# A change to a kernel

A Trainium2 kernel in Tile. Each change is traced through the code before it is run; then its result is given, and at the end why.

## The inputs

From the reference program:

~~~python
D_MODEL = 1024
BATCH = 1
SEQ = 1024
DEPTH = 1
D_MIX = D_MODEL
D_RWKV = D_MIX // 2
D_CONV = D_MIX - D_RWKV
HEAD_DIM = 64
N_RWKV_HEADS = D_RWKV // HEAD_DIM
N_CONV_GROUPS = D_CONV // HEAD_DIM
W_LORA = 32
A_LORA = 32
V_LORA = 32
G_LORA = 96
CONV_WIDTH = 31
FFN_CONV_WIDTH = 3
D_FF = 2816
GLU_COLS = 2 * D_CONV
RWKV_COLS = 3 * D_RWKV + W_LORA + A_LORA + G_LORA
COLS_FIRST = GLU_COLS + RWKV_COLS
COLS_REST = COLS_FIRST + V_LORA
RMS_EPS = 1e-6
LN_EPS = 1e-5
GN_EPS = 64e-5
kernel_name = "rwkv7_conformer_hymba_convffn_trunk"
_drawn_inputs = setup_inputs
def setup_inputs(seed: int = 0) -> dict:
    key = jax.random.key(seed)
    ks = iter(jax.random.split(key, 40))
    f32 = jnp.float32
    def nrm(shape, scale):
        return jax.random.normal(next(ks), shape, f32) * scale
    def unif(shape, lo, hi):
        return jax.random.uniform(next(ks), shape, f32, lo, hi)
    L, Lr = DEPTH, DEPTH - 1
    return {
        "x": nrm((BATCH, SEQ, D_MODEL), 1.0),
        "w_in_first": nrm((D_MODEL, COLS_FIRST), D_MODEL ** -0.5),
        "mu_first": unif((RWKV_COLS,), 0.0, 1.0),
        "w_in_rest": nrm((Lr, D_MODEL, COLS_REST), D_MODEL ** -0.5),
        "mu_rest": unif((Lr, RWKV_COLS + V_LORA), 0.0, 1.0),
        "vres_v0": nrm((Lr, D_RWKV), 0.5),
        "vres_up": nrm((Lr, V_LORA, D_RWKV), 0.1),
        "decay_w0": unif((L, D_RWKV), -6.0, 1.0),
        "decay_up": nrm((L, W_LORA, D_RWKV), 0.1),
        "iclr_a0": nrm((L, D_RWKV), 0.5),
        "iclr_up": nrm((L, A_LORA, D_RWKV), 0.1),
        "gate_up": nrm((L, G_LORA, D_RWKV), G_LORA ** -0.5),
        "k_k": 0.85 + nrm((L, D_RWKV), 0.05),
        "k_a": 1.0 + nrm((L, D_RWKV), 0.05),
        "r_k": nrm((L, N_RWKV_HEADS, HEAD_DIM), 0.1),
        "lnx_g": 1.0 + nrm((L, D_RWKV), 0.05),
        "lnx_b": nrm((L, D_RWKV), 0.01),
        "cconv_w": nrm((L, CONV_WIDTH, D_CONV), CONV_WIDTH ** -0.5),
        "cconv_b": nrm((L, D_CONV), 0.01),
        "cln_g": 1.0 + nrm((L, D_CONV), 0.05),
        "cln_b": nrm((L, D_CONV), 0.01),
        "w_out": nrm((L, D_MIX, D_MODEL), D_MIX ** -0.5),
        "norm_pre_mix": 1.0 + nrm((L, D_MODEL), 0.05),
        "norm_post_mix": 1.0 + nrm((L, D_MODEL), 0.05),
        "norm_pre_ffn": 1.0 + nrm((L, D_MODEL), 0.05),
        "norm_post_ffn": 1.0 + nrm((L, D_MODEL), 0.05),
        "ffn_up": nrm((L, D_MODEL, 2 * D_FF), D_MODEL ** -0.5),
        "ffn_conv_w": nrm((L, FFN_CONV_WIDTH, 2 * D_FF), FFN_CONV_WIDTH ** -0.5),
        "ffn_conv_b": nrm((L, 2 * D_FF), 0.01),
        "ffn_down": nrm((L, D_FF, D_MODEL), D_FF ** -0.5),
    }
def setup_inputs(seed=0):
    import zlib
    import numpy as np
    out = dict(_drawn_inputs(seed))
    spreads = {}
    factors = {'decay_up': 3.732, 'lnx_b': 8.0, 'cconv_b': 4.803, 'cln_b': 8.0, 'ffn_conv_b': 7.022}
    for name, (base, spread) in spreads.items():
        noise = np.random.default_rng([zlib.crc32(name.encode()), seed]).standard_normal(out[name].shape)
        drawn = base * np.exp(spread * noise) if base else spread * noise
        out[name] = __import__('jax').numpy.asarray(drawn.astype(out[name].dtype))
    for name, factor in factors.items():
        out[name] = (out[name] * factor).astype(out[name].dtype)
    return out
~~~

## The kernel

This version passes the check below. Parts that the changes do not touch are left out, as marked.

~~~python
import math
from contextlib import ExitStack, contextmanager
from itertools import cycle
from types import SimpleNamespace
import numpy as np
import concourse.bacc as bacc
import concourse.bass as bass
import concourse.mybir as mybir
import concourse.tile as tile
from concourse.bass_utils import run_bass_kernel_spmd
F32 = mybir.dt.float32
F32R = mybir.dt.float32r
BF16 = mybir.dt.bfloat16
AF = mybir.ActivationFunctionType
ALU = mybir.AluOpType
AX = mybir.AxisListType
PSUM = bass.MemoryType.PSUM
DRAM = bass.MemoryType.DRAM
P = 128
SEQ = 1024
D = 1024
KT = D // P
HALF = 512
QUARTER = 256
CH = 64
NCH = QUARTER // CH
NH = 8
D_RWKV = 512
D_CONV = 512
W_LORA = 32
A_LORA = 32
G_LORA = 96
CONV_W = 31
D_FF = 2816
FT = D_FF // P
HT = FT // 2
GLU = 2 * D_CONV
RMS_EPS = 1e-6
LN_EPS = 1e-5
GN_EPS = 64e-5
HELD = 5
DECAY = math.exp(-0.5)
BUFS = {"v": 2, "gd": 1, "pt": 6, "kk": 1, "l8": 5, "ca": 6, "ck": 6, "r": 2,
        "mixr": 1, "co": 4, "po": 1, "c": 4, "t2": 2}
EARLY, KEPT = 12, 8
JOINT = 10
PLAIN = FT - JOINT
PRIO = {"first": -1000, "top": 100000, "rwkv": 1000, "norm": 200000, "conv": 300000, "proj": 400000}
PARAMS = [
# ... lines 50 to 52 left out
    ("pre_mix", 8), ("pre_ffn", 8), ("cw", 4 * CONV_W),
    ("fw", 3 * 2 * FT), ("fb", 2 * FT),
]
POFF = {}
# ... lines 57 to 60 left out
NPAR = _o
CONSTS = [("ident", 128), ("blk", 128), ("mask", 65), ("scan", 256)]
COFF = {}
# ... lines 64 to 67 left out
NCONST = _o
def constants():
    c = np.zeros((P, NCONST), np.float32)
    def put(name, v):
        c[:, COFF[name][0]:COFF[name][1]] = v
    i = np.arange(P)
    put("ident", np.eye(P))
    put("blk", (i[:, None] // 64) == (i[None, :] // 64))
    put("mask", (i[:, None] % CH) <= np.arange(-1, CH)[None, :])
    put("scan", (np.arange(QUARTER) % CH != 0)[None, :])
    return c
class Trunk:
    def __init__(self, ctx, tc, a):
        self.ctx, self.tc, self.nc, self.a = ctx, tc, tc.nc, a
        self.at = dict(PRIO)
        self.n = 0
        self.low_pool = True
    def nm(self, s):
        self.n += 1
        return f"{s}_{self.n}"
    @contextmanager
    def stream(self, name):
        old, self.tc.cur_priority = self.tc.cur_priority, self.at[name]
        yield
        self.at[name], self.tc.cur_priority = self.tc.cur_priority, old
    def bank(self, tag="pb"):
        return self.psum.tile([P, 512], F32, tag=tag, bufs=self.banks[tag], name=self.nm(tag))
    def tl(self, tag, shape, dt=F32):
        return self.mix.tile(shape, dt, tag=tag, bufs=BUFS[tag], name=self.nm(tag))
    def par(self, name, j, n=P):
        c = POFF[name] + j
        return self.params[:n, c:c + 1]
    def con(self, name):
        return self.const[:, COFF[name][0]:COFF[name][1]]
    def mm(self, out, lhsT, rhs, start=True, stop=True, skip=False):
        return self.nc.tensor.matmul(out, lhsT, rhs, start=start, stop=stop, skip_group_check=skip)
    def after(self, i, first):
        self.tc.add_manual_dep(
            i.ins, first.ins.name,
            mybir.DependencyInfo(mybir.DependencyClass.NoSync, mybir.DependencyReason.DATA),
            reason="the bank's first matmul clears it")
    def chain(self, ins):
        for a, b in zip(ins, ins[1:]):
            self.after(b, a)
    def transpose(self, out, in_, n=P):
        self.nc.tensor.transpose(out, in_, self.con("ident")[:n, :n])
    def rstd(self, out, ssum, scale, eps, tag="var"):
        n = out.shape[1]
        v = self.small.tile([P, 8], F32, tag=tag, bufs=2, name=self.nm("var"))
        self.nc.vector.tensor_scalar(v[:, :n], ssum, scale, eps, ALU.mult, ALU.add)
        self.nc.gpsimd.tensor_tensor(out, v[:, :n], self.mhalf[:, :n], ALU.pow)
    def split(self, hi, lo, src, pool=False):
        eng = self.nc.gpsimd if pool else self.nc.vector
        return self.nc.scalar.copy(hi, src), eng.tensor_tensor(lo, src, hi.bitcast(F32), ALU.subtract)
    def weight(self, src, shape, home=None, held=None, kept=None):
        with self.tc.high_priority():
            raw = (self.f2p.tile(shape, F32, tag="f2", name=self.nm("wr")) if held is self.hp else
                   self.wp.tile(shape, F32, tag="wr", bufs=3, name=self.nm("wr")))
# ... lines 126 to 128 left out
            elif home:
                hi, lo = (home[0].tile(shape, F32R, tag=t, bufs=BUFS[t], name=self.nm("wm")) for t in home[1:])
            else:
                hi, lo = (self.wp.tile(shape, F32R, tag=t, bufs=2, name=self.nm(t)) for t in ("wh", "wl"))
# ... lines 133 to 140 left out
    def setup(self):
        nc, tc, ctx, a = self.nc, self.tc, self.ctx, self.a
        pool = lambda name, **kw: ctx.enter_context(tc.tile_pool(name=name, bufs=1, **kw))
        self.cp = pool("const")
        self.small = ctx.enter_context(tc.tile_pool(name="small", bufs=4))
        self.wp = ctx.enter_context(tc.tile_pool(name="wp", bufs=1))
        self.hp = ctx.enter_context(tc.tile_pool(name="hp", bufs=2 * KT))
        self.dp = pool("dram", space=DRAM)
        self.rowp = pool("rowp")
        self.psum = pool("psum", space=PSUM)
        cp = self.cp
        self.params = cp.tile([P, NPAR], F32, name="params")
        self.const = cp.tile([P, NCONST], F32, name="const")
# ... lines 154 to 157 left out
        self.mhalf = cp.tile([P, 8], F32, name="mhalf")
        nc.gpsimd.memset(self.mhalf, -0.5)
        self.mixd = self.dp.tile([SEQ, D], F32, name="mixd")
        self.early = self.dp.tile([EARLY, P, HALF], F32, name="early")
        self.x1d = self.dp.tile([SEQ, D], F32, name="x1d")
        self.ssq = cp.tile([P, 8, 4], F32, name="ssq")
        self.lows = self.dp.tile([22, 2, P, 4, P], F32, name="lows")
        self.sums = self.dp.tile([4, HT, P, 512], F32, name="sums")
        self.plain = self.dp.tile([PLAIN, P, HALF], F32, name="plain")
        self.usums = self.dp.tile([4, P, 512], F32, name="usums")
        self.ecarry = cp.tile([P, 2, EARLY, 2], F32, name="ecarry")
    def setup_mixer(self, ctx):
        nc, tc, a = self.nc, self.tc, self.a
        pool = lambda name, bufs=1: ctx.enter_context(tc.tile_pool(name=name, bufs=bufs))
        cp = pool("mconst")
        self.mix = pool("mix")
        self.banks = {"pb": 2, "pc": 1, "pe": 2}
        self.xs = [self.psum.tile([P, 512], F32, name=f"xs{g}") for g in range(2)]
        self.wa = cp.tile([P, HALF], F32, name="wa")
        self.dw = cp.tile([P, 16 + 1024], F32, name="dw")
        nc.gpsimd.memset(self.dw[0:64, 528:1040], 0.0)
        self.Y = self.psum.tile([P, 512], F32, name="Y")
        self.lora = cp.tile([G_LORA, D_RWKV], F32, name="lora")
        nc.sync.dma_start(self.lora, a["lora"][:G_LORA, 2])
        self.lw = cp.tile([96, 2, D_RWKV], F32R, name="lw")
        for e in range(2):
            raw = self.wp.tile([P, D_RWKV], F32, tag="wr", bufs=3, name=self.nm("wr"))
            nc.sync.dma_start(raw, a["lora"][:, e])
            nc.scalar.copy(self.lw[:, e], raw[0:96])
            low = self.lw[64:96, e]
            nc.gpsimd.tensor_tensor(low, raw[64:96], low.bitcast(F32), ALU.subtract)
        self.lx = cp.tile([96, 2, QUARTER], F32R, name="lx")
        n = POFF["k_k"]
        self.omu = cp.tile([P, n], F32, name="omu")
        nc.vector.tensor_scalar(self.omu, self.params[:, :n], -1.0, 1.0, ALU.mult, ALU.add)
        self.hw0 = cp.tile([P, 8], F32, name="hw0")
        nc.vector.tensor_scalar(self.hw0, self.params[:, POFF["w0"]:POFF["w0"] + 8], 0.5, None, ALU.mult)
        self.ka = cp.tile([P, 8], F32, name="ka")
        ka = self.params[:, POFF["k_a"]:POFF["k_a"] + 4]
        nc.vector.tensor_scalar(self.ka[:, 0:4], ka, 0.5, None, ALU.mult)
        nc.vector.tensor_scalar(self.ka[:, 4:8], ka, -0.5, 1.0, ALU.mult, ALU.add)
        cw = self.params[:, POFF["cw"]:POFF["cw"] + 4 * CONV_W]
        nc.vector.tensor_scalar(cw, cw, 0.5, None, ALU.mult)
        self.carry = cp.tile([P, n], F32, name="carry")
        self.ccarry = cp.tile([P, 4, CONV_W - 1], F32, name="ccarry")
    def channels(self, rows, gname, hs, toks, tags=("pn",), diags=None):
        nc = self.nc
        n = len(rows) * P
# ... lines 206 to 222 left out
    def pair(self, what, pool):
        return tuple(pool.tile([P, HALF], F32R, tag="h", name=self.nm(what)) for _ in range(2))
    def pairs(self, what, pool=None):
        return [self.pair(what, pool or self.hp) for _ in range(KT)]
    def load_rows(self, h, rows):
        for t, row in enumerate(rows):
            rs = slice(h * HALF + t * P, h * HALF + (t + 1) * P)
            for j in range(2):
                self.nc.sync.dma_start(row[j], self.a["x"][rs, j * 512:(j + 1) * 512])
    def norm_rows(self, rows):
        nc = self.nc
        for t, row in enumerate(rows):
            ss = self.small.tile([P, 4], F32, tag="ss", name=self.nm("ss"))
            if t % 2:
                bs = self.small.tile([P, 4, 6], F32, tag="gn", bufs=3, name=self.nm("bs"))[:, 0:2]
# ... lines 238 to 248 left out
            nc.vector.tensor_scalar(row[1], row[1], ss[:, 3:4], None, ALU.mult)
    def project(self, src, m, hs, halves=False, kept=None):
        ps = self.bank()
        low = lambda j: kept and (kept[0], self.lows[kept[1], j, :, :, :m])
        if halves:
            ws = [self.weight(src[j], [P, 4, m], kept=low(j)) for j in range(2)]
            for ts in (slice(0, 256), slice(256, 512)):
                for k in range(KT):
                    (wh, wl), (hi, lo) = ws[k // 4], hs[k]
                    self.mm(ps[:m, ts], wh[:, k % 4], hi[:, ts], start=k == 0, stop=False)
                    self.mm(ps[:m, ts], wh[:, k % 4], lo[:, ts], start=False, stop=False)
                    self.mm(ps[:m, ts], wl[:, k % 4], hi[:, ts], start=False, stop=k == KT - 1)
            return ps
        for j in range(2):
            wh, wl = self.weight(src[j], [P, 4, m], kept=low(j))
            for kk in range(4):
                hi, lo = hs[4 * j + kk]
                first, last = j == 0 and kk == 0, j == 1 and kk == 3
                self.mm(ps[:m], wh[:, kk], hi, start=first, stop=False)
                self.mm(ps[:m], wh[:, kk], lo, start=False, stop=False)
                self.mm(ps[:m], wl[:, kk], hi, start=False, stop=last)
        return ps
    def shift(self, ps, out, mu, h, n=P):
        nc = self.nc
        m = self.params[:n, mu:mu + 1]
        with self.tc.high_priority():
            nc.scalar.activation(out, ps[:n], AF.Copy, scale=self.omu[:n, mu:mu + 1])
            if h == 1:
                nc.vector.scalar_tensor_tensor(
                    out[:, 0:1], self.carry[:n, mu:mu + 1], m, out[:, 0:1], ALU.mult, ALU.add)
            else:
                nc.vector.tensor_copy(self.carry[:n, mu:mu + 1], ps[:n, HALF - 1:HALF])
            nc.vector.scalar_tensor_tensor(
                out[:, 1:], ps[:n, :HALF - 1], m, out[:, 1:], ALU.mult, ALU.add)
    def wa_in(self, h, hs, st):
        nc = self.nc
        ps = self.project(self.a["w_wa"], 64, hs, kept=(h, 21))
        wa = self.wa[0:64]
        self.shift(ps, wa, POFF["mu_wa"], h, 64)
        nc.scalar.activation(wa[:W_LORA], wa[:W_LORA], AF.Tanh)
        st["wa"] = wa
    def gate_in(self, h, hs, st):
        nc = self.nc
        ps = self.project(self.a["w_g"], G_LORA, hs, kept=(h, 20))
        g = self.tl("gd", [G_LORA, HALF])
        self.shift(ps, g, POFF["mu_g"], h, G_LORA)
        nc.scalar.activation(g, g, AF.Tanh, scale=0.5)
        nc.vector.tensor_scalar(g, g, 0.5, 0.5, ALU.mult, ALU.add)
        st["g"] = g
    def rkv_in(self, h, hs, st, name):
        name, pp = name
        j = "rkv".index(name)
        if name == "v":
            t = self.tl("v", [P, 2, HALF])
        else:
            t = self.row("row", 4).rearrange("p (l t) -> p l t", l=2)
        for l in range(2):
            i = 4 * j + 2 * pp + l
            ps = self.project(self.a["w_in"][i], P, hs, h == 0 and name == "k" and pp == l == 0, (h, i))
            self.shift(ps, t[:, l], POFF["mu_r"] + i, h)
        st[name, pp] = t
# ... lines 310 to 329 left out
    def conv(self, st, i):
        nc = self.nc
        c, co, acc = st["c", i], self.tl("co", [P, HALF]), self.bank("pc")
        st["co", i] = co
        w = lambda j: self.par("cw", i * CONV_W + j)
        nc.scalar.activation(acc, c[:, :HALF], AF.Identity, scale=w(0), bias=self.par("cb", i))
        for j in range(1, CONV_W):
            out = co if j == CONV_W - 1 else acc
            nc.vector.scalar_tensor_tensor(out, c[:, j:j + HALF], w(j), acc, ALU.mult, ALU.add)
    def conv_norm(self, st):
        nc = self.nc
        co = [st["co", i] for i in range(4)]
        for t in range(4):
            sl = slice(t * P, (t + 1) * P)
            ps = self.bank("pc")
            for i in range(4):
                self.transpose(ps[:, i * P:(i + 1) * P], co[i][:, sl])
            bs = self.small.tile([P, 6], F32, tag="cs", name=self.nm("bs"))
            nc.vector.bn_stats(bs, ps)
            mv = self.small.tile([P, 4], F32, tag="cs", name=self.nm("mv"))
            nc.vector.bn_aggr(mv[:, 0:2], bs)
            self.rstd(mv[:, 2:3], mv[:, 1:2], 1.0, LN_EPS, "cv")
            xn = self.tl("t2", [P, D_CONV])
            nc.vector.tensor_scalar(xn, ps, mv[:, 0:1], mv[:, 2:3], ALU.subtract, ALU.mult)
            ps = self.bank("pc")
            for i in range(4):
                self.transpose(ps[:, i * P:(i + 1) * P], xn[:, i * P:(i + 1) * P])
            for i in range(4):
                st["normed"] = nc.scalar.activation(co[i][:, sl], ps[:, i * P:(i + 1) * P], AF.Silu,
                                     bias=self.par("cln_b", i), scale=self.par("cln_g", i))
    def elementwise(self, w):
# ... lines 361 to 367 left out
        w.GE = self.small.tile([P, NCH, NH], F32, tag="GE", bufs=2, name=self.nm("GE"))
# ... lines 369 to 385 left out
        for pp in range(2):
# ... lines 387 to 410 left out
            gd = self.small.tile([P, 2 * NCH], F32, tag="gd", bufs=4, name=self.nm("gd"))
# ... lines 412 to 430 left out
    def scores(self, w, j):
        nc = self.nc
        AR, BK = w.AR, w.BK
# ... lines 434 to 437 left out
        for c in (2 * j, 2 * j + 1):
            CA = self.tl("ca", [P, NH, CH])
# ... lines 440 to 449 left out
    def keys(self, w):
# ... lines 451 to 455 left out
        for c in range(NCH):
# ... lines 457 to 459 left out
            CK = self.tl("ck", [P, NH, CH])
# ... lines 461 to 468 left out
    def bonus(self, w):
        nc = self.nc
        for pp in range(2):
            bo = self.bank("pe")
            b = w.bon[pp]
            self.mm(bo, self.con("blk"), b.rearrange("p l t -> p (l t)"))
            nc.vector.tensor_tensor(b, bo.rearrange("p (l t) -> p l t", l=2),
                                    w.st["v", pp][:, :, w.off:w.off + QUARTER], ALU.mult)
    def inverses(self, w):
# ... lines 478 to 487 left out
        for j in range(1, 15):
            n = 15 - j
            tmp = self.small.tile([P, 56], F32, tag="sub", bufs=1, name=self.nm("sub"))
# ... lines 491 to 494 left out
    def merge(self, w):
# ... lines 496 to 508 left out
        ps = self.bank("pe")
        U = NCH * NH
# ... lines 511 to 536 left out
        def second(c, ps, tm, u):
            return self.mm(ps[0:32, u * 32:(u + 1) * 32], tm[:, u], RT[32:64, 8 * c + u, 32:64])
        def done(c, ps):
            us = slice(8 * c, 8 * c + 8)
            nc.scalar.copy(RT[0:32, us, 32:64], heads(ps[0:32, 0:256]))
            if c % 2:
                cs = slice(c - 1, c + 1)
                for hd in range(2):
                    w.merged = nc.scalar.copy(lv[64:128, hd, :, cs], w.AR[64 * hd:64 * hd + 64, :, cs, 0])
# ... lines 546 to 564 left out
    def values(self, w, c):
        R = w.R[c]
        for g in range(2):
            ps = self.xs[g][0:64, 256:512]
            for l in range(2):
                self.transpose(ps[:, l * P:(l + 1) * P],
                               w.st["v", g][:, l, w.off + c * CH:w.off + (c + 1) * CH])
            self.nc.scalar.copy(R[0:64, 4 * g:4 * g + 4], ps.rearrange("p (h t) -> p h t", h=4))
    def recurrence(self, w, c, mixr, last):
# ... lines 574 to 587 left out
        XG = []
        for g, gs in enumerate(groups):
            x = self.small.tile([P, 4, CH], F32, tag="XG", bufs=2, name=self.nm("XG"))
# ... lines 591 to 615 left out
    def finish(self, w, j, mixr):
# ... lines 617 to 621 left out
        s = self.small.tile([P, 3, 4, 2], F32, tag="gn", name=self.nm("gn"), bufs=3)
# ... lines 623 to 631 left out
        ps, gp = self.bank("pe"), self.bank("pe")
# ... lines 633 to 645 left out
    def w_out(self, h, mixr, co, behind=None):
        nc = self.nc
        if h == 0:
            acts = self.pairs("m")
        else:
            acts = []
            for _ in range(2):
                two = [self.tl("l8", [P, 4, HALF], F32R) for _ in range(2)]
                acts += [tuple(b[:, k] for b in two) for k in range(4)]
        with ExitStack() as gate:
            if behind is not None:
                gate.enter_context(self.tc.issue_after(behind.ins))
            for k in range(KT):
                self.split(*acts[k], mixr[:, k] if k < 4 else co[k - 4])
        def evac(ch, pss, post):
            for b, ps in enumerate(pss):
                o = self.tl("t2", [P, 512])
                with self.tc.high_priority():
                    nc.vector.tensor_tensor(
                        o.rearrange("p (t c) -> p t c", t=2), ps.rearrange("p (t c) -> p t c", t=2),
                        post.unsqueeze(1).broadcast_to([P, 2, 256]), ALU.mult)
                    for t in range(2):
                        tt = 4 * h + 2 * b + t
                        c = slice(t * 256, (t + 1) * 256)
                        nc.scalar.activation(ps[:, c], ps[:, c], AF.Square, accum_out=self.ssq[:, tt, ch:ch + 1])
                r = h * HALF + b * 256
                nc.sync.dma_start(
                    self.mixd[r:r + 256, ch * 256:(ch + 1) * 256].rearrange("(t p) c -> p t c", t=2),
                    o.rearrange("p (t c) -> p t c", t=2))
        for ch in range(4):
            post = self.tl("po", [P, 256])
            nc.sync.dma_start(post, self.a["post_mix"][:, ch * 256:(ch + 1) * 256].broadcast_to([P, 256]))
            pss = self.xs if ch == 1 else [self.bank("pe" if h and ch == 2 else "pb") for _ in range(2)]
            for k2 in range(KT // 2):
                wh, wl = self.weight(self.a["w_out"][ch, k2], [P, 2, 256], (self.mix, "ca", "ck") if h else None)
                for t in range(4):
                    for kk in range(2):
                        k = 2 * k2 + kk
                        hi, lo = acts[k]
                        s = slice(t * P, (t + 1) * P)
                        out = pss[t // 2][:, (t % 2) * 256:(t % 2 + 1) * 256]
                        start = k == 0 and t % 2 == 0
                        i = self.mm(out, hi[:, s], wh[:, kk], start=start, stop=False, skip=True)
                        if start:
                            first = i
                        elif k == 0 and kk == 0:
                            self.after(i, first)
                        self.mm(out, hi[:, s], wl[:, kk], start=False, stop=False, skip=True)
                        self.mm(out, lo[:, s], wh[:, kk], start=False, stop=k == KT - 1, skip=True)
            evac(ch, pss, post)
    def setup_ffn(self, ctx):
        nc, tc = self.nc, self.tc
        pool = lambda name, bufs=1: ctx.enter_context(tc.tile_pool(name=name, bufs=bufs))
        cp = pool("fconst")
        self.turn = cycle([lambda: self.xs[0], lambda: self.xs[1]]
                          + [lambda t=t: Trunk.bank(self, t) for t in ("pe", "pe", "pb", "pb")])
        self.bank = lambda tag="pb": self.Y if tag == "pn2" else Trunk.bank(self, "pc") if tag == "pn" else next(self.turn)()
        self.nrowp = pool("nrowp")
        self.ap = pool("actp", 2 * (FT - KT) - KEPT)
        self.h1p = pool("h1p", 2 * KT)
        self.tp = pool("tp", 8)
        self.f2p = pool("f2p", 6)
        self.post_ffn = cp.tile([P, D], F32, name="post_ffn")
        nc.sync.dma_start(self.post_ffn, self.a["post_ffn"].broadcast_to([P, D]))
        self.fcarry = cp.tile([P, 2, FT, 2], F32, name="fcarry")
        self.fss = cp.tile([P, 8, 2], F32, name="fss")
    def row(self, tag, n):
        return (self.rowp if tag == "row" else self.nrowp).tile([P, D], F32, tag=tag, bufs=n, name=self.nm(tag))
    def norm_ffn(self, h, row, piece, hs, ahead=2, tags=("pn",), dg=None, pool=None):
# ... lines 715 to 717 left out
        def channels(tp):
            if not tp:
                hs.extend(self.pairs("f", pool))
            ts = slice(2 * tp, 2 * tp + 2)
            self.channels(rows[ts], "pre_ffn", hs, slice(tp * 256, (tp + 1) * 256), tags, diags[ts] or None)
        r = self.small.tile([P, 8], F32, tag="nr", bufs=1, name=self.nm("nr"))
        sf = self.small.tile([P, 4, 4], F32, tag="sf", bufs=1, name=self.nm("sf"))
        nc.vector.tensor_reduce(r[:, 0:4], self.ssq[:, 4 * h:4 * h + 4], AX.X, ALU.add)
        self.rstd(r[:, 4:8], r[:, 0:4], 1.0 / D, RMS_EPS)
        for t in range(4):
# ... lines 728 to 743 left out
            else:
                nc.vector.tensor_scalar(dg[:, t], self.con("ident"), s[:, 3:4], None, ALU.mult)
                diags.append(dg[:, t])
            rows.append((x[:, :512], x[:, 512:]))
            yield
        channels(1)
    def taps(self, h, i, br, ps, acc):
        nc = self.nc
        ch = br * FT + i
        carry = (self.ecarry if i < EARLY else self.fcarry)[:, br, i]
        w = lambda j: self.par("fw", j * 2 * FT + ch)
        with self.tc.high_priority():
            nc.scalar.activation(acc, ps, AF.Identity, scale=w(2), bias=self.par("fb", ch))
            if h == 0:
                nc.scalar.copy(carry, ps[:, HALF - 2:])
            else:
                for c, k, j in ((0, 1, 1), (0, 0, 0), (1, 1, 0)):
                    a = acc[:, c:c + 1]
                    nc.scalar.activation(a, carry[:, k:k + 1], AF.Identity, scale=w(j), bias=a)
            for j in (1, 0):
                o = 2 - j
                nc.vector.scalar_tensor_tensor(acc[:, o:], ps[:, :HALF - o], w(j), acc[:, o:], ALU.mult, ALU.add)
    def ffn_pair(self, h, hs, i, temp, out=None):
        nc = self.nc
        accs = []
        for br in range(2):
            ps = self.project(self.a["ffn_up"][br * FT + i], P, hs)
            accs.append(temp())
            self.taps(h, i, br, ps, accs[br])
        nc.scalar.activation(accs[0], accs[0], AF.Gelu_apprx_tanh)
        out = accs[0] if out is None else out
        self.gated = nc.vector.tensor_tensor(out, accs[0], accs[1], ALU.mult)
        return out
    def beside(self, *parts):
        with ExitStack() as gate:
            for mark in (self.gated, self.low, self.load):
                gate.enter_context(self.tc.issue_after(mark.ins))
            for p in parts:
                next(p, None)
    def four(self, ps, w, hs, start, stop):
        wh, wl = w
        for k, (hi, lo) in enumerate(hs):
            self.mm(ps, wh[:, k], hi, start=start and k == 0, stop=False, skip=True)
            self.mm(ps, wh[:, k], lo, start=False, stop=False, skip=True)
            self.mm(ps, wl[:, k], hi, start=False, stop=stop and k == 3, skip=True)
    def gates(self, hs, acts, firsts, side):
        nc = self.nc
        old = []
        def second(i, ps, act):
            self.four(ps, self.weight(self.a["ffn_up"][i, 1], [P, 4, P]), hs[4:], False, True)
            self.taps(0, i, 0, ps, act)
            self.gated = nc.scalar.activation(act, act, AF.Gelu_apprx_tanh)
        for n, i in enumerate(range(PLAIN, FT)):
            ps = self.bank()
            self.four(ps, self.weight(self.a["ffn_up"][i, 0], [P, 4, P]), hs[:4], True, True)
            with self.tc.high_priority():
                nc.vector.tensor_copy(firsts[n], ps)
            old.append((i, ps, acts[n]))
            if n >= 3:
                second(*old.pop(0))
# ... lines 804 to 807 left out
    def act_sums(self, h0, h1, S):
        nc = self.nc
        f = lambda t: t.bitcast(F32)
        add = lambda o, x, y: nc.vector.tensor_tensor(o, x, y, ALU.add)
        sub = lambda o, x, y: nc.vector.tensor_tensor(o, x, y, ALU.subtract)
        def pair(n, hi, lo, src):
            self.split(hi, lo, src)
            S[n].append((hi, lo))
        for k in range(4):
            a11, a12, a21, a22 = h0[k], h0[4 + k], h1[k], h1[4 + k]
            two = [p.tile([P, D], F32R, tag=t, bufs=4, name=self.nm("s")) for p, t in ((self.nrowp, "nrow"), (self.rowp, "row"))]
            x, y, z = (self.f2p.tile([P, HALF], F32, tag="f2", name=self.nm("r")) for _ in range(3))
            whole = lambda out, a: add(out, f(a[0]), f(a[1]))
            whole(z, a11)
            whole(x, a21)
            sub(z, z, x)
            pair(3, *a11, z)
            whole(y, a22)
            add(x, x, y)
            pair(1, two[0][:, :512], two[0][:, 512:], x)
            yield
            sub(y, y, z)
            pair(2, two[1][:, :512], two[1][:, 512:], y)
            whole(z, a12)
            sub(z, z, y)
            pair(4, *a12, z)
            yield
    def shared(self, i, S, A22, act0, act1, raws):
        nc = self.nc
        temp = lambda: self.f2p.tile([P, HALF], F32, tag="f2", name=self.nm("acc"))
        kview = lambda t: t.rearrange("p (k m) -> p k m", k=4)
        up = self.a["ffn_up"]
        def add(out, x, y):
            with self.tc.high_priority():
                nc.vector.tensor_tensor(out, x, y, ALU.add)
        if raws is None:
            T = lambda n: self.weight(kview(self.usums[n - 1]), [P, 4, P])
            b22 = lambda: self.weight(up[FT + i, 1], [P, 4, P])
        else:
            with self.tc.high_priority():
                b11, b12, b21, b22r = raws
                for n in (1, 3, 0, 2):
                    self.load = nc.sync.dma_start(kview(raws[n]), up[n % 2 * FT + i, n // 2])
                t3 = self.wp.tile([P, HALF], F32, tag="wr", bufs=3, name=self.nm("t3"))
                self.four_sums(b11, b12, b21, b22r, t3)
            def pair(raw):
                with self.tc.high_priority():
                    hi, lo = (self.wp.tile([P, HALF], F32R, tag=t, bufs=2, name=self.nm(t)) for t in ("wh", "wl"))
                    self.low = self.split(hi, lo, raw, True)[1]
                return kview(hi), kview(lo)
            T = lambda n: pair((b12, b11, t3, b21)[n - 1])
            b22 = lambda: pair(b22r)
        x, y, z = (self.bank() for _ in range(3))
        self.four(x, T(2), S[2], True, True)
        add(act1, act1, x)
        self.four(y, T(1), S[1], True, True)
        W = temp()
        add(W, act1, y)
        self.four(z, T(3), S[3], True, True)
        add(x, W, z)
        self.four(y, b22(), S[4], False, True)
        add(y, act1, y)
        self.four(z, T(4), A22, False, True)
        add(z, act1, z)
        two = [temp() for _ in range(2)]
        self.taps(0, i, 1, y, two[0])
        nc.vector.tensor_tensor(act0, act0, two[0], ALU.mult)
        self.taps(1, i, 0, z, act1)
        nc.scalar.activation(act1, act1, AF.Gelu_apprx_tanh)
        self.taps(1, i, 1, x, two[1])
        nc.vector.tensor_tensor(act1, act1, two[1], ALU.mult)
    def four_sums(self, b11, b12, b21, b22, t3):
        sub = lambda o, x, y, op=ALU.subtract: self.nc.gpsimd.tensor_tensor(o, x, y, op)
        sub(t3, b22, b12)
        sub(b12, b12, b11)
        sub(b11, t3, b11, ALU.add)
        sub(b21, b21, b11)
    def weight_sums(self):
        nc, a = self.nc, self.a
        work = [(lambda r, c, j=j: a["ffn_down"][c, r * HT + j], lambda n, j=j: self.sums[n - 1, j]) for j in range(HT)]
        work.insert(2, (lambda r, c: a["ffn_up"][c * FT + PLAIN, r].rearrange("p k m -> p (k m)"),
                        lambda n: self.usums[n - 1]))
        for src, dst in work:
            b = [self.tp.tile([P, 512], F32, tag="tp", name=self.nm("b")) for _ in range(4)]
            for n in range(4):
                nc.sync.dma_start(b[n], src(n // 2, n % 2))
            self.four_sums(*b, b[3])
            for n, t in ((3, 3), (1, 1), (2, 0), (4, 2)):
                nc.sync.dma_start(dst(n), b[t])
            yield
    def ffn_out(self, tt, f):
        nc = self.nc
        rs = slice(tt * P, (tt + 1) * P)
        cut = lambda c: slice(c * 512, (c + 1) * 512)
        xs = [self.f2p.tile([P, 512], F32, tag="f2", name=self.nm("x")) for _ in range(2)]
        for c, x in enumerate(xs):
            nc.sync.dma_start(x, self.x1d[rs, cut(c)])
        s = self.small.tile([P, 2], F32, tag="ss", name=self.nm("ss"))
# ... lines 906 to 910 left out
    def ffn_down(self, acts):
# ... lines 912 to 915 left out
        B = lambda r, c: lambda j: self.a["ffn_down"][c, r * HT + j]
        T = lambda n: lambda j: self.sums[n - 1, j]
        X = [self.bank() for _ in range(4)]
        Y = [self.bank(t) for t in ("pb", "pb", "pn", "pn2")]
        halves = lambda: [row[:, c * 512:(c + 1) * 512] for row in (self.row("nrow", 4) for _ in range(2)) for c in range(2)]
        four = lambda: [self.tp.tile([P, 512], F32, tag="tp", name=self.nm("c")) for _ in range(4)]
        def tt(out, a, b, op=ALU.add):
            nc.vector.tensor_tensor(out, a, b, op)
            return out
        def s3(j):
            return tt(self.f2p.tile([P, HALF], F32, tag="f2", name=self.nm("s3")), A11[j], A21[j], ALU.subtract)
        def product(banks, src, wt, start, after, then=lambda j: None, held=(), soon=True):
            ops, n = [], HT - len(held)
            for j in range(HT):
# ... lines 930 to 947 left out
        def mms(ps, t, op, start, stop):
            return [self.mm(ps, a[:, t * P:(t + 1) * P], w, start=start and i == 0, stop=stop and i == 2, skip=True)
                    for i, (a, w) in enumerate(op)]
        def norm(h, t, c, f, src, junk):
            nc.scalar.activation(junk, src, AF.Square, accum_out=self.fss[:, 4 * h + t, c:c + 1])
            tt(f, src, self.post_ffn[:, c * 512:(c + 1) * 512], ALU.mult)
# ... lines 954 to 957 left out
        product(X, lambda j: A12[j], B(1, 0), False, lambda t: norm(
            0, t, 0, c11[t], X[t], self.f2p.tile([P, 512], F32, tag="f2", name=self.nm("junk"))))
        c21 = four()
        late = []
        def hold(j, every=2):
            if j % every == 1 and len(late) < HELD:
                late.append(self.weight(B(1, 1)(HT - HELD + len(late)), [P, 512], held=self.hp))
        def after4(j):
            tt(A22[j], A21[j], A22[j])
        def after5(j):
            hold(j, 3)
            tt(A11[j], A22[j], A11[j], ALU.subtract)
        def after6(j):
            hold(j)
            tt(A12[j], A12[j], A11[j], ALU.subtract)
        product(Y, lambda j: A22[j], T(4), False, lambda t: tt(c21[t], s1[t], Y[t]), after4)
        product(X, lambda j: A22[j], T(1), True, lambda t: tt(s7[t], s7[t], X[t]), after5)
        def second(t):
            tt(c21[t], c21[t], Y[t])
            tt(s1[t], s1[t], Y[t])
            norm(1, t, 0, c21[t], c21[t], Y[t])
            tt(s7[t], s7[t], s1[t])
            norm(1, t, 1, s7[t], s7[t], Y[t])
            self.ffn_out(4 + t, (c21[t], s7[t]))
        def last(t):
            tt(s1[t], s1[t], X[t])
            norm(0, t, 1, s1[t], s1[t], X[t])
            self.ffn_out(t, (c11[t], s1[t]))
        product(Y, lambda j: A11[j], T(2), True, second, after6, soon=False)
        product(X, lambda j: A12[j], B(1, 1), False, last, held=late)
    def run(self):
        nc = self.nc
        self.setup()
        sts = [{}, {}]
        with ExitStack() as ctx:
            self.setup_mixer(ctx)
            h0, early = self.mixer(sts)
        with ExitStack() as ctx:
            self.setup_ffn(ctx)
            h1 = []
            norm = self.norm_ffn(1, lambda: self.row("nrow", 4),
                                 lambda: self.f2p.tile([P, HALF], F32, tag="f2", name=self.nm("m")), h1, 3,
                                 ("pn", "pn2"), pool=self.h1p)
            sums = self.weight_sums()
            temp = lambda: self.f2p.tile([P, HALF], F32, tag="f2", name=self.nm("acc"))
            act = lambda: self.ap.tile([P, HALF], F32, tag="act", name=self.nm("act"))
            for i, e in enumerate(early[:KEPT]):
                nc.sync.dma_start(self.early[i], e)
            one = [self.ffn_pair(0, h0, i, temp, act()) for i in range(EARLY, PLAIN)]
            both = [[act() for _ in range(JOINT)] for _ in range(2)]
            turn = cycle((True, False))
            self.gates(h0, *both, lambda: self.beside(*[norm] if len(h1) == 0 else [norm, sums] if next(turn) else []))
            list(norm)
            S = [[] for _ in range(5)]
            ss = self.act_sums(h0, h1, S)
            for i in range(PLAIN):
                nc.sync.dma_start(self.plain[i], self.ffn_pair(1, h1, i, temp))
                self.beside(sums, ss)
            list(ss)
            list(sums)
            raws = [self.h1p.tile([P, HALF], F32, tag="h", name=self.nm("b")) for _ in range(8)]
            for n, i in enumerate(range(PLAIN, FT)):
                self.shared(i, S, h1[4:], both[0][n], both[1][n], raws[n % 2 * 4:n % 2 * 4 + 4] if n else None)
            kept = []
            for i in range(0, KEPT, 2):
                two = self.row("row", 4)
                nc.sync.dma_start(two.rearrange("p (i t) -> p i t", i=2), self.early[i:i + 2].rearrange("i p t -> p i t"))
                kept += [two[:, :HALF], two[:, HALF:]]
            back = [self.hp.tile([P, HALF], F32, tag="h", name=self.nm("act")) for _ in range(2 * KT)]
            for i in range(KEPT, EARLY):
                nc.sync.dma_start(back[PLAIN + i - KEPT], self.early[i])
            for i in range(PLAIN):
                nc.sync.dma_start(back[i], self.plain[i])
            acts = [kept + back[PLAIN:] + one + both[0], back[:PLAIN] + both[1]]
            self.ffn_down(acts)
    def mixer(self, sts):
        nc, tc = self.nc, self.tc
        W = [None] * 4
        mixes = [None] * 2
        def project(h, hs, names):
            with self.stream("proj"):
                for n in names.split():
                    if n == "w":
                        self.wa_in(h, hs, sts[h])
                    elif n == "g":
                        self.gate_in(h, hs, sts[h])
                    elif n[0] == "u":
                        self.glu_in(h, hs, sts[h], int(n[1]))
                    else:
                        self.rkv_in(h, hs, sts[h], (n[0], int(n[1])))
        def weave(*parts):
            with self.stream("rwkv"):
                parts = list(parts)
                while parts:
                    parts = [p for p in parts if next(p, parts) is None]
        def quarter(q):
            W[q] = SimpleNamespace(off=(q % 2) * QUARTER, st=sts[q // 2], GD=[], bon=[], R=[], CA=[], CK=[])
            return self.elementwise(W[q])
        def chunk(q, c):
            with self.stream("rwkv"):
                if c == 0:
                    W[q].R.append(self.R)
                self.values(W[q], c)
                self.recurrence(W[q], c, mixes[q // 2], q == 3 and c == NCH - 1)
        def step(fn, q, *args):
            if q < 4:
                with self.stream("rwkv"):
                    fn(W[q], *args)
        def prepare(q):
            c = lambda i: chunk(q - 1, i) if q else None
            f = lambda i: step(self.finish, q - 1, i, mixes[(q - 1) // 2]) if q else None
            c(0)
            if q == 2:
                c(1)
                f(0)
            step(self.scores, q, 0)
            step(self.scores, q, 1)
            if q == 2:
                c(2)
                c(3)
                f(1)
                c = f = lambda i: None
            c(1)
            step(self.keys, q)
            step(self.inverses, q)
            if q != 2:
                step(self.bonus, q)
            c(2)
            if q % 2:
                weave(self.merge(W[q]))
            c(3)
            f(0)
            f(1)
            if q in (0, 2):
                weave(self.merge(W[q]), quarter(q + 1))
        def conv(h, i, behind=None):
            with ExitStack() as gate, self.stream("conv"):
                if behind is not None:
                    gate.enter_context(tc.issue_after(behind.ins))
                self.conv(sts[h], i)
        def conv_norm(h):
            with self.stream("conv"):
                self.conv_norm(sts[h])
        def channels(rows, hs):
            with self.stream("norm"):
                self.channels(rows, "pre_mix", hs, slice(0, HALF), ("pe", "pb", "pb"))
# ... lines 1104 to 1131 left out
        hs = self.pairs("h")
        channels(rows, hs)
        mixes[0] = self.tl("mixr", [P, 4, HALF])
        prepare(1)
        project(1, hs, "k0 k1 w r0 r1")
        weave(quarter(2))
        conv(0, 2, W[1].mark)
        conv(0, 3, W[1].mark)
        conv_norm(0)
        project(1, hs, "u0 u1 u2 u3")
        prepare(2)
        project(1, hs, "v0 v1 g")
        step(self.bonus, 2)
        conv(1, 0, sts[0]["normed"])
        conv(1, 1, sts[0]["normed"])
        with self.stream("proj"):
            self.w_out(0, mixes[0], [sts[0]["co", i] for i in range(4)])
        mixes[1] = self.tl("mixr", [P, 4, HALF])
        prepare(3)
        with self.stream("top"):
            h0 = []
            dg = self.tl("kk", [P, 4, QUARTER]).rearrange("p a (b t) -> p (a b) t", b=2)
            list(self.norm_ffn(0, lambda: self.row("row", 4), lambda: self.tl("pt", [P, HALF]), h0, 2,
                               ("pb",), dg))
        conv(1, 2, W[3].mark)
        conv(1, 3)
        conv_norm(1)
        early = []
        with self.stream("proj"):
            piece = lambda: self.tl("pt", [P, HALF])
            for i in range(EARLY):
                if i >= KEPT:
                    early.append(self.early[i])
                    nc.sync.dma_start(early[-1], self.ffn_pair(0, h0, i, piece))
                    continue
                if i % 2 == 0:
                    two = self.row("row", 4)
                early.append(self.ffn_pair(0, h0, i, piece, two[:, i % 2 * HALF:(i % 2 + 1) * HALF]))
        prepare(4)
        with self.stream("proj"):
            self.w_out(1, mixes[1], [sts[1]["co", i] for i in range(4)], W[3].merged)
        return h0, early
def pack(ins):
    f = lambda n: np.asarray(ins[n], np.float32)
    out = {}
    out["x"] = f("x").reshape(SEQ, D)
    w = f("w_in_first")
    def kmajor(cols):
        m = cols.shape[1]
        return np.ascontiguousarray(cols.reshape(2, 4, P, m).transpose(0, 2, 1, 3))
    q0 = GLU
    starts = [q0 + i * P for i in range(12)] + [i * P for i in range(8)]
    out["w_in"] = np.stack([kmajor(w[:, s:s + P]) for s in starts])
    o3 = q0 + 3 * D_RWKV
    out["w_wa"] = kmajor(w[:, o3:o3 + W_LORA + A_LORA])
    out["w_g"] = kmajor(w[:, o3 + W_LORA + A_LORA:])
    lora = np.zeros((P, 3, D_RWKV), np.float32)
    for i in range(3):
        lora[32 * i:32 * i + 32, 0] = f("decay_up")[0]
        lora[32 * i:32 * i + 32, 1] = f("iclr_up")[0]
    lora[:G_LORA, 2] = f("gate_up")[0]
    out["lora"] = lora
    def rows(m, nk):
        return np.ascontiguousarray(m.reshape(nk, P, 2, 512).transpose(2, 0, 1, 3))
    out["w_out"] = np.ascontiguousarray(
        f("w_out")[0].reshape(KT // 2, 2, P, 4, 256).transpose(3, 0, 2, 1, 4))
    out["ffn_down"] = rows(f("ffn_down")[0], FT)
    up = f("ffn_up")[0]
    out["ffn_up"] = np.ascontiguousarray(up.reshape(2, 4, P, 2 * FT, P).transpose(3, 0, 2, 1, 4))
    mu = f("mu_first")
    def pad(v):
        r = np.zeros(P, np.float32)
        r[:v.size] = v
        return r
    o = 3 * D_RWKV
    vals = {
        "mu_r": mu[:512], "mu_k": mu[512:1024], "mu_v": mu[1024:1536],
        "mu_wa": pad(mu[o:o + 64]), "mu_g": pad(mu[o + 64:]),
        "k_k": f("k_k")[0], "k_a": f("k_a")[0], "r_k": f("r_k")[0].reshape(-1),
        "lnx_g": f("lnx_g")[0], "lnx_b": f("lnx_b")[0], "w0": f("decay_w0")[0], "a0": f("iclr_a0")[0],
        "cb": f("cconv_b")[0], "cln_g": f("cln_g")[0], "cln_b": f("cln_b")[0],
        "pre_mix": f("norm_pre_mix")[0], "pre_ffn": f("norm_pre_ffn")[0],
        "cw": f("cconv_w")[0].reshape(CONV_W, 4, P).transpose(1, 0, 2).reshape(-1),
        "fw": f("ffn_conv_w")[0].reshape(-1), "fb": f("ffn_conv_b")[0],
    }
    out["params"] = np.ascontiguousarray(
        np.concatenate([vals[n].reshape(c, P) for n, c in PARAMS]).T)
    out["consts"] = constants()
    out["post_mix"] = f("norm_post_mix")
    out["post_ffn"] = f("norm_post_ffn")
    return out
def build(nc, arrays):
    a = {n: nc.dram_tensor(n, v.shape, F32, kind="ExternalInput").ap() for n, v in arrays.items()}
    a["out"] = nc.dram_tensor("out", (SEQ, D), F32, kind="ExternalOutput").ap()
    with tile.TileContext(nc, schedule_with_timeline_sim=True) as tc, ExitStack() as ctx:
        Trunk(ctx, tc, a).run()
def kernel(**inputs):
    arrays = pack(inputs)
    nc = bacc.Bacc("TRN2", target_bir_lowering=False, num_devices=1)
    build(nc, arrays)
    res = run_bass_kernel_spmd(nc, [arrays], core_ids=[0])
    return np.asarray(res.results[0]["out"]).reshape(np.shape(inputs["x"]))
~~~

## The check

Each version is built for the chip and then run in the instruction-level simulator with its race detector on. The run must end, and the outputs must be finite and agree with the reference within bounds. A version can fail by a data race, a semaphore race, a deadlock, NaN or inf, wrong values, a read of memory that it has not written, or a refusal by the build. The simulator fills memory that was never written with NaN and refuses most reads of bytes that still belong to an earlier tile. Tile gives a tile its slot at its first write; tiles of one tag take their slots in the order in which the code first writes them, while other ready work may be reordered; a deadlock over slots is found when the kernel is built.

## Change 1, to the kernel above

~~~diff
--- before.py
+++ after.py
@@ -42,7 +42,7 @@
 DECAY = math.exp(-0.5)
 BUFS = {"v": 2, "gd": 1, "pt": 6, "kk": 1, "l8": 5, "ca": 6, "ck": 6, "r": 2,
         "mixr": 1, "co": 4, "po": 1, "c": 4, "t2": 2}
-EARLY, KEPT = 12, 8
+EARLY = 12
 JOINT = 10
 PLAIN = FT - JOINT
 PRIO = {"first": -1000, "top": 100000, "rwkv": 1000, "norm": 200000, "conv": 300000, "proj": 400000}
@@ -701,7 +701,7 @@
                           + [lambda t=t: Trunk.bank(self, t) for t in ("pe", "pe", "pb", "pb")])
         self.bank = lambda tag="pb": self.Y if tag == "pn2" else Trunk.bank(self, "pc") if tag == "pn" else next(self.turn)()
         self.nrowp = pool("nrowp")
-        self.ap = pool("actp", 2 * (FT - KT) - KEPT)
+        self.ap = pool("actp", 2 * JOINT)
         self.h1p = pool("h1p", 2 * KT)
         self.tp = pool("tp", 8)
         self.f2p = pool("f2p", 6)
@@ -765,14 +765,15 @@
                 nc.vector.scalar_tensor_tensor(acc[:, o:], ps[:, :HALF - o], w(j), acc[:, o:], ALU.mult, ALU.add)
     def ffn_pair(self, h, hs, i, temp, out=None):
         nc = self.nc
-        accs = []
+        pss, accs = [], []
         for br in range(2):
-            ps = self.project(self.a["ffn_up"][br * FT + i], P, hs)
+            pss.append(self.project(self.a["ffn_up"][br * FT + i], P, hs))
             accs.append(temp())
-            self.taps(h, i, br, ps, accs[br])
-        nc.scalar.activation(accs[0], accs[0], AF.Gelu_apprx_tanh)
+            self.taps(h, i, br, pss[br], accs[br])
+        gate = pss[0] if h else accs[0]
+        nc.scalar.activation(gate, accs[0], AF.Gelu_apprx_tanh)
         out = accs[0] if out is None else out
-        self.gated = nc.vector.tensor_tensor(out, accs[0], accs[1], ALU.mult)
+        self.gated = nc.vector.tensor_tensor(out, gate, accs[1], ALU.mult)
         return out
     def beside(self, *parts):
         with ExitStack() as gate:
@@ -816,20 +817,29 @@
         for k in range(4):
             a11, a12, a21, a22 = h0[k], h0[4 + k], h1[k], h1[4 + k]
             two = [p.tile([P, D], F32R, tag=t, bufs=4, name=self.nm("s")) for p, t in ((self.nrowp, "nrow"), (self.rowp, "row"))]
-            x, y, z = (self.f2p.tile([P, HALF], F32, tag="f2", name=self.nm("r")) for _ in range(3))
-            whole = lambda out, a: add(out, f(a[0]), f(a[1]))
+            def whole(out, a):
+                nc.scalar.copy(out, f(a[1]))
+                add(out, f(a[0]), out)
+            def copy(src):
+                r = self.f2p.tile([P, HALF], F32, tag="f2", name=self.nm("r"))
+                nc.scalar.copy(r, src)
+                return r
+            x, y, z = self.bank("pn"), self.bank("pn2"), self.bank()
             whole(z, a11)
             whole(x, a21)
-            sub(z, z, x)
+            r = copy(x)
+            sub(z, z, r)
             pair(3, *a11, z)
             whole(y, a22)
-            add(x, x, y)
+            add(x, r, y)
+            sub(y, y, copy(z))
+            yield
             pair(1, two[0][:, :512], two[0][:, 512:], x)
+            pair(2, two[1][:, :512], two[1][:, 512:], y)
             yield
-            sub(y, y, z)
-            pair(2, two[1][:, :512], two[1][:, 512:], y)
+            z = self.bank()
             whole(z, a12)
-            sub(z, z, y)
+            sub(z, z, copy(y))
             pair(4, *a12, z)
             yield
     def shared(self, i, S, A22, act0, act1, raws):
@@ -873,9 +883,9 @@
         self.taps(0, i, 1, y, two[0])
         nc.vector.tensor_tensor(act0, act0, two[0], ALU.mult)
         self.taps(1, i, 0, z, act1)
-        nc.scalar.activation(act1, act1, AF.Gelu_apprx_tanh)
+        nc.scalar.activation(z, act1, AF.Gelu_apprx_tanh)
         self.taps(1, i, 1, x, two[1])
-        nc.vector.tensor_tensor(act1, act1, two[1], ALU.mult)
+        nc.vector.tensor_tensor(act1, z, two[1], ALU.mult)
     def four_sums(self, b11, b12, b21, b22, t3):
         sub = lambda o, x, y, op=ALU.subtract: self.nc.gpsimd.tensor_tensor(o, x, y, op)
         sub(t3, b22, b12)
@@ -991,7 +1001,7 @@
         sts = [{}, {}]
         with ExitStack() as ctx:
             self.setup_mixer(ctx)
-            h0, early = self.mixer(sts)
+            h0 = self.mixer(sts)
         with ExitStack() as ctx:
             self.setup_ffn(ctx)
             h1 = []
@@ -1001,8 +1011,6 @@
             sums = self.weight_sums()
             temp = lambda: self.f2p.tile([P, HALF], F32, tag="f2", name=self.nm("acc"))
             act = lambda: self.ap.tile([P, HALF], F32, tag="act", name=self.nm("act"))
-            for i, e in enumerate(early[:KEPT]):
-                nc.sync.dma_start(self.early[i], e)
             one = [self.ffn_pair(0, h0, i, temp, act()) for i in range(EARLY, PLAIN)]
             both = [[act() for _ in range(JOINT)] for _ in range(2)]
             turn = cycle((True, False))
@@ -1012,20 +1020,20 @@
             ss = self.act_sums(h0, h1, S)
             for i in range(PLAIN):
                 nc.sync.dma_start(self.plain[i], self.ffn_pair(1, h1, i, temp))
-                self.beside(sums, ss)
+                self.beside(sums, *[ss] * (2 if i % 3 == 0 else 1))
             list(ss)
             list(sums)
             raws = [self.h1p.tile([P, HALF], F32, tag="h", name=self.nm("b")) for _ in range(8)]
             for n, i in enumerate(range(PLAIN, FT)):
                 self.shared(i, S, h1[4:], both[0][n], both[1][n], raws[n % 2 * 4:n % 2 * 4 + 4] if n else None)
             kept = []
-            for i in range(0, KEPT, 2):
+            for i in range(0, 8, 2):
                 two = self.row("row", 4)
                 nc.sync.dma_start(two.rearrange("p (i t) -> p i t", i=2), self.early[i:i + 2].rearrange("i p t -> p i t"))
                 kept += [two[:, :HALF], two[:, HALF:]]
             back = [self.hp.tile([P, HALF], F32, tag="h", name=self.nm("act")) for _ in range(2 * KT)]
-            for i in range(KEPT, EARLY):
-                nc.sync.dma_start(back[PLAIN + i - KEPT], self.early[i])
+            for i in range(8, EARLY):
+                nc.sync.dma_start(back[PLAIN + i - 8], self.early[i])
             for i in range(PLAIN):
                 nc.sync.dma_start(back[i], self.plain[i])
             acts = [kept + back[PLAIN:] + one + both[0], back[:PLAIN] + both[1]]
@@ -1156,21 +1164,16 @@
         conv(1, 2, W[3].mark)
         conv(1, 3)
         conv_norm(1)
-        early = []
         with self.stream("proj"):
             piece = lambda: self.tl("pt", [P, HALF])
             for i in range(EARLY):
-                if i >= KEPT:
-                    early.append(self.early[i])
-                    nc.sync.dma_start(early[-1], self.ffn_pair(0, h0, i, piece))
-                    continue
                 if i % 2 == 0:
                     two = self.row("row", 4)
-                early.append(self.ffn_pair(0, h0, i, piece, two[:, i % 2 * HALF:(i % 2 + 1) * HALF]))
+                nc.sync.dma_start(self.early[i], self.ffn_pair(0, h0, i, piece, two[:, i % 2 * HALF:(i % 2 + 1) * HALF]))
         prepare(4)
         with self.stream("proj"):
             self.w_out(1, mixes[1], [sts[1]["co", i] for i in range(4)], W[3].merged)
-        return h0, early
+        return h0
 def pack(ins):
     f = lambda n: np.asarray(ins[n], np.float32)
     out = {}
~~~

### Trace

1. The hunks in order.
   - Constants: `KEPT` is removed; `EARLY = 12` stays.
   - `setup_ffn`: pool `actp` is sized `2 * JOINT`.
   - `ffn_pair`: PSUM tiles are collected in `pss`. For h = 1 the GELU result goes into `pss[0]`, and the product reads it from there.
   - `act_sums`: x, y and z move from `f2` SBUF tiles to banks (`pc`, `self.Y`, one from the turn). New `f2` copies appear, and there are three yields per k.
   - `shared`: the second GELU writes bank z, and the product reads z.
   - `run`: the stores of `early[:KEPT]` go. `beside` takes `ss` twice when i % 3 == 0. Literals 8 replace `KEPT`.
   - `mixer`: every early piece goes to a half of a `row` tile and is stored at once. Only `h0` is returned.

2. Pool `actp`. FT = 2816 / 128 = 22 and KT = 8, so the old size was 2·14 − 8 = 20, and the new one is 2·10 = 20. PLAIN = 12, so `range(EARLY, PLAIN)` is empty and `one` is []. `both` takes 10 + 10 = 20 `act` tiles, exactly the slots. No growth.

3. Name removal. The printed uses of `KEPT` are all replaced. `early` is no longer used in `run`, which now unpacks a single `h0`, matching `return h0`. Part of `mixer` is left out, and a use there is not guessed at.

4. Early rows in `mixer`. For i = 0, `two` is a fresh row with 4 slots. `ffn_pair(0, ...)` writes `two[:, 0:512]`, and the DMA sends that to `early[0]`. i = 1 fills `two[:, 512:1024]`. At i = 8 the fifth row is requested. Could it wait for ever? Its slot belongs to the row of i = 0 and 1, whose last accessors are the two DMAs already in the code ahead of it, and those need only earlier products. i = 10 takes the sixth row in the same way. The four rows of `norm_ffn` precede all of these, and their consumers produce `h0`, which the pairs read anyway. No cycle.
   The `pt` tag has 6 slots. Each pair takes two, both dead after the product; for i ≥ 8 the DMA no longer reads `pt`, so they die sooner.

5. Who reads `early`? `kept` loads `self.early[i:i + 2]` for i = 0, 2, 4, 6, and `back[PLAIN + i - 8]` loads indices 8 to 11 into `back[12..15]`. `back` has 16 tiles and `plain` fills 0 to 11. All 12 slices of `early` are written once, in `mixer`, before these reads. `early` is a tile of the DRAM pool, so Tile places the wait between each store and its load. `acts` is 8 + 4 + 0 + 10 = 22 and 12 + 10 = 22.

6. `ffn_pair` with h = 1. `pss[0]` is a whole [P, 512] fp32 bank. `taps` reads it, then `nc.scalar.activation(gate, accs[0], ...)` writes it. ScalarE may write PSUM in a 4-byte dtype. The product has `gate` in PSUM and `accs[1]` in SBUF. The Trainium skill's PSUM page says two PSUM tensor inputs would make VectorE read the second as zeros; here there is one. With h = 0 `gate` is `accs[0]`, so the arithmetic is as it was.
   Is `pss[0]` overwritten by the second project? The turn is xs0, xs1, pe, pe, pb, pb. Two consecutive entries are always different banks: the pe pair has `"pe": 2`, the pb pair `"pb": 2`, and pb followed by xs0 also differs. The next user of the same bank waits for the product through tile tracking.

7. `act_sums`, by hand for k = 0. Write A11, A21, A22, A12 for the hi + lo sums.
   - `whole(z, a11)`: ScalarE copies lo to z, then `add(out, f(a[0]), out)` has one SBUF and one PSUM input: z = A11.
   - x = A21 and r = A21. `sub(z, z, r)` gives z = A11 − A21, with r in SBUF.
   - `pair(3, *a11, z)`: ScalarE rounds z into hi of a11. VectorE subtracts hi (SBUF) from z (PSUM) into lo. The old a11 was already read by `whole`, so overwriting it is as before.
   - y = A22; `add(x, r, y)` gives x = A21 + A22, one PSUM input.
   - `sub(y, y, copy(z))` gives y = A22 − A11 + A21, one PSUM input. The old code computed the same y after the yield.
   - After the yield: pair 1 from x, pair 2 from y, each with one PSUM input on VectorE.
   - Then z is a new bank, z = A12, and `sub(z, z, copy(y))` gives A12 − y, into pair 4.
   S[1] to S[4] each gain one entry per k, with the old values. No GpSimd operand is in PSUM, since `split` is called with `pool=False`.

8. Banks across the yields. x is in `pc` and y in `self.Y`. Between yields run `ffn_pair(1, ...)`, which draws only from the turn (xs, pe, pb), and `weight_sums`, which takes no bank. So x and y are untouched. The first z is last read by `copy(z)`, before the first yield; the second z dies in `pair(4, ...)`. Neither is held over a pair of projects.
   For k = 1, `self.bank("pn")` asks for the one `pc` slot. The previous x had its last read in pair 1 of k = 0, earlier in the code, so the slot frees. `self.Y` is one tile; its rewrite waits for `copy(y)`. `list(norm)` runs before `ss`, so the norm's use of these banks is ahead in code.

9. Stale `has_written` bits. The engine writes leave the bits alone. The next matmul into any such bank in the pairs is `start=k == 0`-style in `project`, and in `shared` each of x, y, z opens with `start` True. The first matmul overwrites. In `ffn_down`, `product` is partly left out, so its first flags cannot be read in full.

10. Turn phase. `act_sums` adds two turns per k, 8 in all. Does `ffn_down` still get distinct banks? X takes four turns and the two "pb" requests in Y take two more, because every tag other than pn and pn2 goes to `next(self.turn)()`. Six consecutive turns give xs0, xs1, two pe and two pb from any phase; Y[2] and Y[3] are `pc` and `self.Y`. Eight different banks. `gates` runs earlier, at its old phase.

11. `beside` counts. 12 yields are needed. i = 0, 3, 6, 9 give two steps and the others one, 16 in all; i = 8 makes the twelfth, and `next(p, None)` absorbs the end. `list(ss)` finishes the rest. The gate adds order edges only to earlier marks, so no backward edge arises.
   `f2` has 6 slots. A pair holds two, and the copies are dead before each yield. `two[0]` and `two[1]` are first written after a yield, still in k order: four nrow and four row, each within 4 slots. The row slots are freed by the step 4 DMAs.

12. `shared`. `taps(1, i, 0, z, act1)` reads z before GELU overwrites it; z's add into act1's chain is finished too. The product reads z (PSUM) and `two[1]` (SBUF). x is a different bank, so `taps(1, i, 1, x, ...)` does not disturb z. The next trip draws the other three turns. ScalarE and VectorE on one bank are ordered by tile dependencies, which covers the collision that the PSUM page of the Trainium skill warns of.

13. Weighing. No fault is found in the printed lines. The riskiest new access is `add(x, r, y)`, which with both sums in PSUM would have broken the limit of one PSUM tensor input; `r = copy(x)` puts one in SBUF and closes it. Next is y kept in `self.Y` over yields, closed by pairs drawing from `self.turn` alone. The forecast is that the version passes, with the left-out lines as residual risk.

Verdict before the run: it passes the check (chance of passing: 88 in 100).

### Result

The version passed the check. It also gave the right result on a Trainium2 chip.

## Why change 1 passed

A near version deadlocked:

~~~text
DeadlockException: Deadlock detected!
Tile act_1223_8159 (needed by I-8795, InstActivation from kernel.py::756) is waiting for a slot of tag 'act' of pool 'actp' (bufs=20); all of that tag's slots are held by act_1199_8065, act_1214_8150, act_1215_8151, act_1216_8152, act_1217_8153, act_1218_8154, act_1219_8155, act_1220_8156, act_1221_8157, act_1222_8158, act_1224_8160, act_1225_8161, act_1226_8162, act_1227_8163, act_1228_8164, act_1229_8165, act_1230_8166, act_1231_8167, act_1232_8168, act_1233_8169.
[cut]
~~~

From that version to this one (the hunks that bear on the fault; 7 others are left out):

~~~diff
--- before.py
+++ after.py
@@ -43,5 +43,5 @@
 BUFS = {"v": 2, "gd": 1, "pt": 6, "kk": 1, "l8": 5, "ca": 6, "ck": 6, "r": 2,
         "mixr": 1, "co": 4, "po": 1, "c": 4, "t2": 2}
-EARLY, KEPT = 11, 8
+EARLY = 12
 JOINT = 10
 PLAIN = FT - JOINT
@@ -702,5 +702,5 @@
         self.bank = lambda tag="pb": self.Y if tag == "pn2" else Trunk.bank(self, "pc") if tag == "pn" else next(self.turn)()
         self.nrowp = pool("nrowp")
-        self.ap = pool("actp", 2 * (FT - KT) - KEPT)
+        self.ap = pool("actp", 2 * JOINT)
         self.h1p = pool("h1p", 2 * KT)
         self.tp = pool("tp", 8)
@@ -1002,6 +1012,4 @@
             temp = lambda: self.f2p.tile([P, HALF], F32, tag="f2", name=self.nm("acc"))
             act = lambda: self.ap.tile([P, HALF], F32, tag="act", name=self.nm("act"))
-            for i, e in enumerate(early[:KEPT]):
-                nc.sync.dma_start(self.early[i], e)
             one = [self.ffn_pair(0, h0, i, temp, act()) for i in range(EARLY, PLAIN)]
             both = [[act() for _ in range(JOINT)] for _ in range(2)]
~~~

The version passes because the live `act` tiles number exactly the slots. `EARLY = 12` equals PLAIN = 22 − 10 = 12, so `one = [self.ffn_pair(0, h0, i, temp, act()) for i in range(EARLY, PLAIN)]` is empty. `both` then takes 2·10 = 20 tiles from `pool("actp", 2 * JOINT)`.

The near version had `EARLY, KEPT = 11, 8`. Its pool was also 20, from 2·(22 − 8) − 8, but `range(11, 12)` made one more tile, giving 21. The message fits: the holders are act_1199, likely the tile of `one`, and 19 of the 20 from act_1214 to act_1233. The waiter act_1223 is the tenth of that run, likely the last of `both[0]`, whose first write is the activation in `taps` under `second`. All of these tiles go into `acts` for `ffn_down`, which the code reaches only after `gates` and after `shared` has rewritten every pair of `both`, so none is released in time.

The deciding rule, that simultaneously live tiles of a tag may not exceed its bufs, comes from the code's counts and the message. The near version's deadlock gave no program. The PSUM changes in `act_sums` keep to the limit of one PSUM tensor input per VectorE instruction on the skill's PSUM page, because `r = copy(x)`, `copy(z)` and `copy(y)` each put one operand in SBUF.

The trace in hindsight. The forecast was right. Step 2 decided it: 20 slots, `one` empty, 20 tiles, the count on which the near version failed with 21. Step 13 ranked `add(x, r, y)` as riskiest; the near run instead points at step 2's count, which had been closed correctly. Recounted and sound: 12 yields reached at i = 8, 16 steps offered, 8 turns from `act_sums`, 22 tiles in each half of `acts`. Steps 3 and 9 rested partly on left-out lines of `mixer` and `product`; the passes in simulator and on the chip settle those doubts for this version and these inputs.

To carry over. When a change moves a range bound or a pool size, count the tiles of that tag that stay live until a late common reader and compare with bufs: a list comprehension that yields one item instead of none is enough to deadlock the build.
